# A change to a kernel

A Trainium2 kernel in raw Bass. Each change is traced through the code before it is run; then its result is given, and at the end why.

## The inputs

From the reference program:

~~~python
D_MODEL = 1024
BATCH = 1
SEQ = 512
DEPTH = 1
CONV_WIDTH = D_MODEL // 2
CONV_K = 3
GLA_HEADS = 4
GLA_DV = (D_MODEL // 2) // GLA_HEADS
GLA_DK = GLA_DV // 2
GLA_K = GLA_HEADS * GLA_DK
GLA_V = GLA_HEADS * GLA_DV
GLA_GATE_RANK = 16
GLA_TAU = 16.0
GLA_CHUNK = 64
MIX_WIDTH = CONV_WIDTH + GLA_V
IN_COLS = 3 * CONV_WIDTH + 2 * GLA_K + 2 * GLA_V + GLA_GATE_RANK
PEER_HEADS = 8
PEER_N_KEYS = 128
PEER_N_EXPERTS = PEER_N_KEYS * PEER_N_KEYS
PEER_TOPK = 16
PEER_QDIM = 256
PEER_HALF = PEER_QDIM // 2
PEER_BLOCK = 128
LN_EPS = 1e-5
RMS_EPS = 1e-6
kernel_name = "hybrid_conv_gla_peer_deepnorm_adaln"
_drawn_inputs = setup_inputs
def setup_inputs(seed: int = 0) -> dict:
    key = jax.random.key(seed)
    ks = jax.random.split(key, 20)
    beta = (8.0 * DEPTH) ** -0.25
    f32 = jnp.float32
    nrm = lambda k, shape, s: (jax.random.normal(k, shape, f32) * s)
    return {
        "x": nrm(ks[0], (BATCH, SEQ, D_MODEL), 1.0),
        "c": nrm(ks[1], (BATCH, D_MODEL), 1.0),
        "w_mod": nrm(ks[2], (D_MODEL, 6 * D_MODEL), 0.5 * D_MODEL ** -0.5),
        "b_mod": nrm(ks[3], (6 * D_MODEL,), 0.02),
        "w_in": nrm(ks[4], (D_MODEL, IN_COLS), D_MODEL ** -0.5),
        "conv_w": nrm(ks[5], (CONV_K, CONV_WIDTH), CONV_K ** -0.5),
        "gla_gate_up": nrm(ks[6], (GLA_GATE_RANK, GLA_K), GLA_GATE_RANK ** -0.5),
        "gla_gate_bias": nrm(ks[7], (GLA_K,), 0.1),
        "gla_norm_g": 1.0 + nrm(ks[8], (GLA_V,), 0.02),
        "w_out": nrm(ks[9], (MIX_WIDTH, D_MODEL), beta * MIX_WIDTH ** -0.5),
        "ln1_g": 1.0 + nrm(ks[10], (D_MODEL,), 0.02),
        "ln1_b": nrm(ks[11], (D_MODEL,), 0.02),
        "peer_wq": nrm(ks[12], (D_MODEL, PEER_HEADS * PEER_QDIM), D_MODEL ** -0.5),
        "peer_subkeys": nrm(ks[13], (PEER_HEADS, 2, PEER_N_KEYS, PEER_HALF), PEER_HALF ** -0.5),
        "peer_u": nrm(ks[14], (PEER_N_EXPERTS, D_MODEL), D_MODEL ** -0.5),
        "peer_v": nrm(ks[15], (PEER_N_EXPERTS, D_MODEL), beta),
        "ln2_g": 1.0 + nrm(ks[16], (D_MODEL,), 0.02),
        "ln2_b": nrm(ks[17], (D_MODEL,), 0.02),
    }
def setup_inputs(seed=0):
    import zlib
    import numpy as np
    out = dict(_drawn_inputs(seed))
    spreads = {}
    factors = {'gla_norm_g': 3.039, 'ln2_g': 2.868, 'ln2_b': 2.874}
    for name, (base, spread) in spreads.items():
        noise = np.random.default_rng([zlib.crc32(name.encode()), seed]).standard_normal(out[name].shape)
        drawn = base * np.exp(spread * noise) if base else spread * noise
        out[name] = __import__('jax').numpy.asarray(drawn.astype(out[name].dtype))
    for name, factor in factors.items():
        out[name] = (out[name] * factor).astype(out[name].dtype)
    return out
~~~

## The kernel

This version passes the check below. Parts that the changes do not touch are left out, as marked.

~~~python
from contextlib import ExitStack
import concourse.bass as bass
from concourse import mybir
F32 = mybir.dt.float32
U32 = mybir.dt.uint32
ALU = mybir.AluOpType
ACT = mybir.ActivationFunctionType
P = 128
LN_EPS = 1e-5
RMS_EPS = 1e-6
GLA_TAU = 16.0
CHUNK = 64
TOPK = 16
RING = 8
STEP = 2
LOWEST = -3.0e38
def build(nc, x, c, w_mod, b_mod, w_in, conv_w, gla_gate_up, gla_gate_bias, gla_norm_g, w_out,
          ln1_g, ln1_b, peer_wq, peer_subkeys, peer_u, peer_v, ln2_g, ln2_b, out):
    _, SEQ, D = x.shape
    KC = D // P
    NB = SEQ // P
    CW = conv_w.shape[1]
    CC = CW // P
    RANK, GK = gla_gate_up.shape
    GV = gla_norm_g.shape[0]
    GH = GV // P
    GP = GK // P
    DK = GK // GH
    NCH = SEQ // CHUNK
    HEADS, _, NKEYS, HALF = peer_subkeys.shape
    QD = 2 * HALF
    NG = HEADS * NB
    ALPHA = 2.0 ** 0.25
    assert NB == 4 and HALF == P and NKEYS == P
    ctx = ExitStack()
    with ctx:
        def sb(name, shape, dt=F32):
            return ctx.enter_context(nc.sbuf_tensor(name, shape, dt))
        def psum(name):
            return ctx.enter_context(nc.psum_tensor(name, [P, 1024], F32))
        def sem(name):
            return ctx.enter_context(nc.semaphore(name))
        u_ring = sb("u_ring", [P, RING, D])
        v_ring = sb("v_ring", [P, RING, D])
        x_sb = sb("x_sb", [P, NB, D])
# ... lines 46 to 48 left out
        rows = sb("rows", [P, 6 * D])
        mid = sb("mid", [P, 6656])
# ... lines 51 to 68 left out
        k_ = mid[:, 1024:2048].rearrange("p (c t) -> p c t", c=GP)
        v_ = mid[:, 2048:4096].rearrange("p (b e) -> p b e", b=NB)
        r_ = mid[:, 4096:6144].rearrange("p (h t) -> p h t", h=GH)
        glr = mid[0:RANK, 6144:6656]
        gx0, gx1, gx2 = (gx[:, 1024 * i:1024 * (i + 1)] for i in range(3))
        restart = misc[:, SEQ:2 * SEQ]
# ... lines 75 to 78 left out
        sq = gx1.rearrange("p (i t) -> p i t", i=2)
        rms = gx2.rearrange("p (i t) -> p i t", i=2)
        diag = mid[:, 0:2048].rearrange("p (s t) -> p s t", s=TOPK)
        ln_t = mid[:, 2048:3072]
        fold_tmp = mixT[:, KC - 2:KC, :].rearrange("p k t -> p (k t)")
        qT = mid[:, 4096:5120].rearrange("p (a t) -> p a t", a=2)
        sk_sb = misc[:, 0:2 * HALF].rearrange("p (a n) -> p a n", a=2)
        skT = misc[:, 2 * HALF:4 * HALF].rearrange("p (a n) -> p a n", a=2)
# ... lines 87 to 125 left out
        idx = sb("idx", [P, NB, TOPK], U32)
        mod_cols = rows[:, 0:2 * D]
        lng, lnb = rows[:, 0:D], rows[:, D:2 * D]
# ... lines 129 to 131 left out
        yps = [pa, pb]
        sps = [pd[:, 512 * i:512 * i + 256].rearrange("p (a n) -> p a n", a=2) for i in range(2)]
        s_par = sem("params_landed")
        s_bmod = sem("b_mod_landed")
# ... lines 136 to 139 left out
        s_ln2r = sem("ln2_rows_landed")
        s_wo = sem("w_out_landed")
        s_wq = sem("wq_landed")
        s_u = [sem(f"u_landed{i}") for i in range(RING)]
        s_v = [sem(f"v_landed{i}") for i in range(RING)]
        s_out = sem("out_stored")
        s_const = sem("constants_made")
        s_zero = sem("rows_zeroed")
# ... lines 148 to 177 left out
        s_x1 = sem("x1_ready")
        s_wop = sem("w_out_product_in_psum")
        s_lv = sem("ln_variance_ready")
        s_ls = sem("ln_std_ready")
        s_lnz = sem("w_out_product_read")
# ... lines 183 to 188 left out
        s_qe = sem("query_ready")
# ... lines 190 to 193 left out
        s_idx = sem("idx_ready")
        s_dot = sem("dot_done")
# ... lines 196 to 198 left out
        s_vu = sem("v_rows_used")
        s_yr = sem("y_read")
        s_fin = sem("result_ready")
        WT = 256
# ... lines 203 to 225 left out
        before = [max((m for m in range(j) if job_bank[m] == job_bank[j]), default=None) for j in range(len(jobs))]
        first_job = [min(j for j, job in enumerate(jobs) if job[0] == n) for n in range(len(tiles))]
        last_job = [max(j for j, job in enumerate(jobs) if job[0] == n) for n in range(len(tiles))]
        MT = 3 * KC
        def mod_tile(i):
            return (i, 0) if i < KC else ((i - KC) // 2, 2 * D * (1 + (i - KC) % 2))
        block = ctx.enter_context(nc.Block())
        @block.sync
        def _(sp):
            sp.dma_start(prow[0:8, :], c.rearrange("a (k p) -> (a k) p", p=P)).then_inc(s_par, 16)
            sp.dma_start(prow[8:10, :], gla_gate_bias.rearrange("(k p) -> k p", p=P)).then_inc(s_par, 16)
            sp.dma_start(prow[10:14, :], gla_norm_g.rearrange("(k p) -> k p", p=P)).then_inc(s_par, 16)
            sp.dma_start(prow[14:26, :], conv_w.rearrange("j (k p) -> (j k) p", p=P)).then_inc(s_par, 16)
            sp.wait_ge(s_zero, 1)
            sp.dma_start(rows[0:1, :], b_mod.rearrange("(a n) -> a n", a=1)).then_inc(s_bmod, 16)
            def load_mod(i):
                k, col = mod_tile(i)
                if i >= 4:
                    sp.wait_ge(s_mu, i - 3)
                sp.dma_start(m_ring[:, i % 4, :], w_mod[k * P:(k + 1) * P, col:col + 2 * D]).then_inc(s_m[i % 4], 16)
            def load_win(n):
                if n >= 4:
                    sp.wait_ge(s_job, last_job[n - 4] + 1)
                col = WT * tiles[n]
                width = min(WT, w_in.shape[1] - col)
                sp.dma_start(w_ring[:, n % 4, :, 0:width],
                             w_in[:, col:col + width].rearrange("(k p) c -> p k c", p=P)).then_inc(s_w[n % 4], 16)
            for i in range(4):
                load_mod(i)
            sp.dma_start(x_sb[:, :, :], x[0].rearrange("(b p) d -> p b d", p=P)).then_inc(s_x, 16)
            for i in range(4, KC):
                load_mod(i)
            sp.dma_start(gate_up[:, :], gla_gate_up).then_inc(s_wq, 16)
# ... lines 259 to 261 left out
            for n in range(4, len(tiles)):
# ... lines 263 to 267 left out
                if n == 7:
                    sp.wait_ge(s_mce, 1)
                    sp.dma_start(lng, ln1_g.partition_broadcast(P)).then_inc(s_lnr, 16)
                    sp.dma_start(lnb, ln1_b.partition_broadcast(P)).then_inc(s_lnr, 16)
                if n == 9:
                    sp.wait_ge(s_mu, MT)
                    sp.dma_start(wout[:, :, :], w_out.rearrange("(k p) n -> p k n", p=P)).then_inc(s_wo, 16)
            sp.wait_ge(s_o, GH)
            sp.dma_start(wq_sb[:, :, :], peer_wq[:, 0:QD].rearrange("(k p) c -> p k c", p=P)).then_inc(s_wq, 16)
            sp.dma_start(sk_sb, peer_subkeys[0].rearrange("a n d -> n a d")).then_inc(s_wq, 16)
            sp.wait_ge(s_x1, NB)
            sp.dma_start(lng, ln2_g.partition_broadcast(P)).then_inc(s_ln2r, 16)
            sp.dma_start(lnb, ln2_b.partition_broadcast(P)).then_inc(s_ln2r, 16)
            with sp.Fori(1, HEADS) as h:
                sp.wait_ge(s_ske, h)
                sp.dma_start(wq_sb[:, :, :], peer_wq[:, bass.ds(h * QD, QD)].rearrange("(k p) c -> p k c", p=P)).then_inc(s_wq, 16)
                sp.dma_start(sk_sb, peer_subkeys[bass.ds(h, 1)].rearrange("o a n d -> n (o a) d")).then_inc(s_wq, 16)
            for b in range(NB):
                sp.wait_ge(s_fin, b + 1)
                sp.dma_start(out[0, b * P:(b + 1) * P, :], x_sb[:, b, :]).then_inc(s_out, 16)
            sp.wait_ge(s_out, 16 * NB)
        @block.gpsimd
        def _(pool):
            nc.gpsimd.memset(rows[:, :], 0.0).then_inc(s_zero, 1)
            nc.gpsimd.memset(ident[:, :], 0.0)
            nc.gpsimd.memset(ones[:, :], 1.0)
            nc.gpsimd.memset(causal[:, :], 1.0)
            nc.gpsimd.memset(restart, 1.0)
            nc.gpsimd.iota(seq16[:, :], [[1, TOPK]], base=0, channel_multiplier=0,
                           allow_small_or_imprecise_dtypes=True)
            pool.drain()
            nc.gpsimd.affine_select(out=ident[:, :], in_=ident[:, :], compare_op=ALU.not_equal, fill=1.0,
                                    base=0, pattern=[[-1, P]], channel_multiplier=1)
            nc.gpsimd.affine_select(out=causal[:, :], in_=causal[:, :], compare_op=ALU.is_ge, fill=0.0,
                                    base=0, pattern=[[1, P]], channel_multiplier=-1)
            nc.gpsimd.memset(restart.rearrange("p (n t) -> p n t", t=CHUNK)[:, :, 0:1], 0.0)
            pool.drain()
            nc.gpsimd.memset(causal[0:CHUNK, CHUNK:P], 0.0).then_inc(s_const, 1)
            def gather(ring, table, idx_col, landed):
                pool.indirect_dma_start(ring, None, table[:, :],
                                        bass.IndirectOffsetOnAxis(ap=idx_col, axis=0)).then_inc(landed, 16)
            def slot(h, b, g, u=True, v=True):
                first = isinstance(g, int) and g < 2
                if u:
                    pool.wait_ge(s_idx, g + 1)
                    pool.nop(nofuse=True)
                for s in range(TOPK):
                    if u and s % STEP == 0 and not (g is 0 and s < RING):
                        pool.wait_ge(s_dot, 16 * g + s + STEP - RING)
                        pool.nop(nofuse=True)
                    if u:
                        gather(u_ring[:, s % RING, :], peer_u, idx[:, b, s:s + 1], s_u[s % RING])
                    if v and s == 0 and first:
                        pool.wait_ge(s_wop, NB)
                        pool.nop(nofuse=True)
                    if v and s % STEP == 0 and not (first and s < RING):
                        pool.wait_ge(s_vu, 16 * (g - 1) + s + STEP - RING)
                        pool.nop(nofuse=True)
                    if v:
                        gather(v_ring[:, s % RING, :], peer_v, idx[:, (b - 1) % NB, s:s + 1], s_v[s % RING])
            def times(dst, a, b):
                return nc.gpsimd.tensor_tensor(dst, a, b, ALU.mult)
            def plus(dst, a, b):
                return nc.gpsimd.tensor_tensor(dst, a, b, ALU.add)
            pool.wait_ge(s_rbe, 8)
            pool.wait_ge(s_lnr, 32)
            times(fold_tmp, lnb, scale2)
            pool.drain()
            plus(shift2, shift2, fold_tmp)
            times(scale2, scale2, lng).then_inc(s_fold, 1)
            pool.wait_ge(s_wo, 16)
            for k in range(KC):
                times(wout[:, k, :], wout[:, k, :], gate1).then_inc(s_wg, 1)
            def x1(b):
                pool.wait_ge(s_h2, b + 1)
                times(x_sb[:, b, :], x_sb[:, b, :], lng)
                pool.drain()
                plus(x_sb[:, b, :], x_sb[:, b, :], lnb).then_inc(s_x1, 1)
            x1(0)
            x1(1)
            for b in range(NB):
                slot(0, b, b, v=b > 0)
                if b < 2:
                    x1(b + 2)
            with pool.Fori(1, HEADS) as h:
                for b in range(NB):
                    slot(h, b, h * NB + b)
            slot(HEADS, 0, NG, u=False)
        @block.scalar
        def _(act):
            def copy(dst, src):
                return nc.scalar.activation(dst, src, ACT.Copy)
            act.wait_ge(s_colps, 1)
            copy(pcol[:, 0:26], bank[6][:, 0:26])
# ... lines 362 to 373 left out
            def mod_rows():
                for j in range(8):
                    act.wait_ge(s_rb, j + 1)
                    plus = 0.0 if j // 2 == 1 else 1.0
                    nc.scalar.activation(rows[:, 2 * D + 512 * j:2 * D + 512 * (j + 1)], bank[6 + j % 2],
                                         ACT.Identity, bias=plus).then_inc(s_rbe, 1)
            def gate_logs():
                zz = gx0.rearrange("p (c t) -> p c t", c=GP)
                for i in range(GP):
                    act.wait_ge(s_z, i + 1)
                    nc.scalar.activation(zz[:, i, :], bank[4 + i], ACT.Identity, bias=pcol[:, 8 + i:9 + i])
                act.drain()
                nc.scalar.activation(gx1, gx0, ACT.Abs)
                act.drain()
                nc.scalar.activation(gx1, gx1, ACT.Exp, scale=-1.0)
                act.drain()
                nc.scalar.activation(gx1, gx1, ACT.Ln, bias=1.0).then_inc(s_gs, 1)
            def gate_exps():
                act.wait_ge(s_gv, 1)
                nc.scalar.activation(gx0, gx1, ACT.Exp, scale=1.0 / GLA_TAU).then_inc(s_gs, 1)
                act.wait_ge(s_gv, 2)
                nc.scalar.activation(gx2, gx2, ACT.Exp, scale=1.0 / GLA_TAU).then_inc(s_gs, 1)
                nc.scalar.activation(gx1, gx1, ACT.Exp, scale=-1.0 / GLA_TAU).then_inc(s_gs, 1)
# ... lines 397 to 413 left out
            def square(hd):
                act.wait_ge(s_o, hd + 1)
                nc.scalar.activation(sq[:, hd % 2, :], bank[4 + hd % 2], ACT.Square).then_inc(s_sq, 1)
            def root(hd):
                act.wait_ge(s_msv, hd + 1)
                nc.scalar.activation(rms[:, hd % 2, :], rms[:, hd % 2, :], ACT.Sqrt).then_inc(s_rt, 1)
# ... lines 420 to 441 left out
            root(3)
            def ln_root(n):
                act.wait_ge(s_lv, n)
                nc.scalar.activation(std, mv[:, 1:2], ACT.Sqrt).then_inc(s_ls, 1)
            def copy_subkeys(h):
                act.wait_ge(s_skp, h + 1)
                copy(skT[:, :, :].rearrange("p a n -> p (a n)"), pc[:, 0:2 * NKEYS]).then_inc(s_ske, 1)
            def turned(b):
                act.wait_ge(s_tp, b + 1)
                copy(hT[:, :, b * P:(b + 1) * P],
                     pc[:, :].rearrange("p (k t) -> p k t", k=KC)).then_inc(s_tpe, 1)
            def query(b):
                act.wait_ge(s_qp, b + 1)
                copy(qT[:, :, b * P:(b + 1) * P],
                     pc[:, :].rearrange("p (a t) -> p a t", a=2)[:, :, 0:P]).then_inc(s_qe, 1)
            def softmax_top(g, par):
                act.wait_ge(s_top, g + 1)
                nc.scalar.activation(expo[:, par, :], top[:, par, :], ACT.Exp, bias=ntop[:, par, :],
                                     accum_out=esum[:, par, :]).then_inc(s_exp, 1)
            def slot(h, b, g, more=True, first=False):
                if first:
                    ln_root(2)
                    turned(1)
                    ln_root(3)
                    query(1)
                if more:
                    softmax_top(g + 1, (b + 1) % 2)
                if first:
                    turned(2)
                    ln_root(4)
                    query(2)
                    turned(3)
                    query(3)
                act.wait_ge(s_dot, 16 * g + 16)
                nc.scalar.activation(act_[:, b % 2, :], dots[:, b % 2, :], ACT.Gelu).then_inc(s_gel, 1)
                act.wait_ge(s_coef, g + 1)
                for s in range(TOPK):
                    if not first:
                        act.wait_ge(s_vu, 16 * (g - 1) + s + 1)
                    nc.scalar.activation(diag[:, s, :], ident[:, :], ACT.Copy,
                                         scale=coef[:, b % 2, s:s + 1]).then_inc(s_diag, 1)
            def next_head(h):
                act.wait_ge(s_qp, NB + h)
                copy(qT[:, :, :].rearrange("p a t -> p (a t)"), pc[:, :]).then_inc(s_qe, 1)
                copy_subkeys(h)
            ln_root(1)
            copy_subkeys(0)
            turned(0)
            query(0)
            softmax_top(0, 0)
            for b in range(NB):
                slot(0, b, b, first=b == 0)
                if b == 1:
                    next_head(1)
            with act.Fori(1, HEADS - 1) as h:
                for b in range(NB):
                    slot(h, b, h * NB + b)
                    if b == 1:
                        next_head(h + 1)
            for b in range(NB):
                slot(HEADS - 1, b, NG - NB + b, more=b < NB - 1)
                if b > 0:
                    ln_root(NB + b)
            ln_root(2 * NB)
        @block.vector
        def _(dve):
            dve.wait_ge(s_col, 1)
            dve.wait_ge(s_bmod, 16)
            for i in range(MT):
                k, col = mod_tile(i)
                dve.wait_ge(s_m[i % 4], 16 * (i // 4 + 1))
                acc = rows[:, col:col + 2 * D]
                nc.vector.scalar_tensor_tensor(out=acc, in0=m_ring[:, i % 4, :], scalar=siluc[:, k:k + 1],
                                               in1=acc, op0=ALU.mult, op1=ALU.add).then_inc(s_mu, 1)
# ... lines 516 to 538 left out
            def conv_job(j):
                _, kind, i = jobs[j]
                dve.wait_ge(s_job, j + 1)
                src = bank[job_bank[j]]
                if kind == "ch":
                    at_cc = next(m for m, job in enumerate(jobs) if job[1:] == ("cc", i))
                    dve.wait_ge(s_ja, read_by[at_cc][1])
                    nc.vector.tensor_tensor(uconv[:, i, :], src, cgate[:, i, :], ALU.mult).then_inc(s_jv, 1)
                    return
                y = mixT[:, i, :]
                tap = [pcol[:, 14 + CC * t + i:15 + CC * t + i] for t in range(3)]
                dve.drain()
                nc.vector.tensor_scalar(y, uconv[:, i, :], tap[2], None, ALU.mult)
                dve.drain()
                for back in (1, 2):
                    nc.vector.scalar_tensor_tensor(out=y[:, back:SEQ], in0=uconv[:, i, 0:SEQ - back],
                                                   scalar=tap[2 - back], in1=y[:, back:SEQ],
                                                   op0=ALU.mult, op1=ALU.add)
                    dve.drain()
                nc.vector.tensor_tensor(y, y, src, ALU.mult).then_inc(s_jv, 1)
            ebt = gx0.rearrange("p (c t) -> p c t", c=GP)
            def states(i):
                dve.wait_ge(s_kv, i + 1)
                kv = pb[:, :].rearrange("p (o n e) -> p n o e", o=2, e=P)
                nc.vector.tensor_copy(state[i][:, 0, :], kv[:, 0, 0, :])
                dve.drain()
                for n in range(1, NCH - 1):
                    last = nc.vector.scalar_tensor_tensor(
                        out=state[i][:, n, :], in0=state[i][:, n - 1, :],
                        scalar=ebt[:, i, CHUNK * n + CHUNK - 1:CHUNK * (n + 1)], in1=kv[:, n // 2, n % 2, :],
                        op0=ALU.mult, op1=ALU.add)
                    dve.drain() if n < NCH - 2 else last.then_inc(s_st, 1)
            def mask(hd):
                dve.wait_ge(s_at, hd + 1)
                if hd >= 2:
                    dve.wait_ge(s_o, hd - 1)
                keep = causal[:, :].bitcast(U32).unsqueeze(1).to_broadcast((P, NB, P))
                nc.vector.copy_predicated(attn[:, hd % 2], keep,
                                          bank[6 + hd % 2].rearrange("p (b t) -> p b t", b=NB)).then_inc(s_am, 1)
            def normalise(hd):
                dve.wait_ge(s_ms, hd + 1)
                nc.vector.tensor_scalar(rms[:, hd % 2, :], bank[2 + hd % 2], 1.0 / P, RMS_EPS,
                                        ALU.mult, ALU.add).then_inc(s_msv, 1)
                dve.wait_ge(s_rt, hd + 1)
                nc.vector.reciprocal(rms[:, hd % 2, :], rms[:, hd % 2, :])
                dve.drain()
                y = mixT[:, CC + hd, :]
                nc.vector.tensor_tensor(y, bank[4 + hd % 2], rms[:, hd % 2, :], ALU.mult)
                dve.drain()
                nc.vector.scalar_tensor_tensor(out=y, in0=y, scalar=pcol[:, 10 + hd:11 + hd], in1=r_[:, hd, :],
                                               op0=ALU.mult, op1=ALU.mult).then_inc(s_mix, 1)
# ... lines 590 to 604 left out
            normalise(3)
            for j in range(conv + 8, conv + 12):
                conv_job(j)
            def standardise(n, dst):
                for i in range(2):
                    nc.vector.bn_stats(stats[:, i, :], ln_t[:, 512 * i:512 * (i + 1)])
                dve.drain()
                nc.vector.bn_aggr(mv, stats)
                dve.drain()
                nc.vector.tensor_scalar(mv[:, 1:2], mv[:, 1:2], LN_EPS, None, ALU.add).then_inc(s_lv, 1)
                dve.wait_ge(s_ls, n)
                nc.vector.reciprocal(rstd, std)
                dve.drain()
                nc.vector.tensor_scalar(dst, ln_t, mv[:, 0:1], rstd, ALU.subtract, ALU.mult)
                dve.drain()
            def front(b):
                dve.wait_ge(s_wop, b + 1)
                nc.vector.scalar_tensor_tensor(out=ln_t, in0=x_sb[:, b, :], scalar=ALPHA, in1=yps[(b + 1) % 2][:, :],
                                               op0=ALU.mult, op1=ALU.add).then_inc(s_lnz, 1)
                dve.drain()
                standardise(b + 1, x_sb[:, b, :])
                nc.vector.tensor_tensor(h2[:, b, :], x_sb[:, b, :], scale2, ALU.mult)
                dve.drain()
                nc.vector.tensor_tensor(h2[:, b, :], h2[:, b, :], shift2, ALU.add).then_inc(s_h2, 1)
            def top16(values, best_, where, rest_):
                nc.vector.max(best_[:, 0:8], values)
                dve.drain()
                nc.vector.max_index(where[:, 0:8], best_[:, 0:8], values)
                last = nc.vector.match_replace(out=rest_, in_to_replace=best_[:, 0:8], in_values=values,
                                               imm_value=LOWEST)
                dve.drain()
                nc.vector.max(best_[:, 8:16], rest_)
                dve.drain()
                nc.vector.max_index(where[:, 8:16], best_[:, 8:16], rest_)
                return last
            def select(g, b):
                par = b % 2
                dve.wait_ge(s_sc, g + 1)
                dve.nop(nofuse=True)
                for p in range(2):
                    last = top16(sps[par][:, p, :], best[:, p, :], besti[:, p, :], rest[:, p, :])
                last.then_inc(s_scr, 1)
                dve.drain()
                nc.vector.tensor_tensor(cand, best[:, 0, :].unsqueeze(2).to_broadcast((P, TOPK, TOPK)),
                                        best[:, 1, :].unsqueeze(1).to_broadcast((P, TOPK, TOPK)), ALU.add)
                nc.vector.tensor_copy(bestf, besti)
                dve.drain()
                top16(cand.rearrange("p a b -> p (a b)"), top[:, par, :], pos, cand2.rearrange("p a b -> p (a b)"))
                nc.vector.tensor_scalar(ntop[:, par, :], top[:, par, 0:1], -1.0, None, ALU.mult).then_inc(s_top, 1)
                dve.drain()
                nc.vector.tensor_scalar(part[:, :, 0], pos, 4, None, ALU.logical_shift_right)
                nc.vector.tensor_scalar(part[:, :, 1], pos, TOPK - 1, None, ALU.bitwise_and)
                dve.drain()
                nc.vector.tensor_copy(partf, part)
                dve.drain()
                whole = (P, TOPK, 2, TOPK)
                nc.vector.tensor_tensor(pick, seq16[:, :].unsqueeze(1).unsqueeze(1).to_broadcast(whole),
                                        partf.unsqueeze(3).to_broadcast(whole), ALU.is_equal)
                dve.drain()
                nc.vector.tensor_tensor(pick, pick, bestf.unsqueeze(1).to_broadcast(whole), ALU.mult)
                dve.drain()
                nc.vector.tensor_reduce(keys, pick, mybir.AxisListType.X, ALU.add)
                dve.drain()
                nc.vector.scalar_tensor_tensor(out=idx[:, b, :], in0=keys[:, :, 0], scalar=float(NKEYS),
                                               in1=keys[:, :, 1], op0=ALU.mult, op1=ALU.add).then_inc(s_idx, 1)
                dve.drain()
            def add_y(g, b, into_new):
                dve.wait_ge(s_vu, 16 * g + 16)
                y = yps[b % 2][:, :]
                if into_new:
                    nc.vector.tensor_copy(yacc[:, b, :], y).then_inc(s_yr, 1)
                else:
                    nc.vector.tensor_tensor(yacc[:, b, :], yacc[:, b, :], y, ALU.add).then_inc(s_yr, 1)
            def dot(b, g, s):
                dve.wait_ge(s_u[s % RING], 16 * (2 * g + s // RING + 1))
                row = u_ring[:, s % RING, :]
                nc.vector.tensor_tensor_reduce(out=row, in0=row, in1=h2[:, b, :], scale=1.0, scalar=0.0,
                                               op0=ALU.mult, op1=ALU.add,
                                               accum_out=dots[:, b % 2, s:s + 1]).then_inc(s_dot, 1)
            def weights(b, g):
                dve.wait_ge(s_exp, g + 1)
                nc.vector.reciprocal(rsum, esum[:, b % 2, :])
                dve.drain()
                dve.wait_ge(s_gel, g + 1)
                nc.vector.scalar_tensor_tensor(out=coef[:, b % 2, :], in0=act_[:, b % 2, :], scalar=rsum,
                                               in1=expo[:, b % 2, :], op0=ALU.mult, op1=ALU.mult).then_inc(s_coef, 1)
            def slot(h, b, g, more=True):
                if more:
                    select(g + 1, (b + 1) % NB)
                for s in range(TOPK):
                    dot(b, g, s)
                weights(b, g)
            def finish(b):
                dve.wait_ge(s_x1, b + 1)
                dve.drain()
                nc.vector.tensor_tensor(ln_t, yacc[:, b, :], gate2, ALU.mult)
                dve.drain()
                nc.vector.scalar_tensor_tensor(out=ln_t, in0=x_sb[:, b, :], scalar=ALPHA, in1=ln_t,
                                               op0=ALU.mult, op1=ALU.add)
                dve.drain()
                standardise(NB + b + 1, ln_t)
                nc.vector.tensor_tensor(ln_t, ln_t, lng, ALU.mult)
                dve.drain()
                nc.vector.tensor_tensor(x_sb[:, b, :], ln_t, lnb, ALU.add).then_inc(s_fin, 1)
            front(0)
            dve.drain()
            select(0, 0)
            front(1)
            for s in range(RING):
                dot(0, 0, s)
            front(2)
            for s in range(RING, TOPK):
                dot(0, 0, s)
            select(1, 1)
            front(3)
            weights(0, 0)
            for b in range(1, NB):
                slot(0, b, b)
                add_y(b - 1, b - 1, True)
            nc.vector.memset(yacc[:, NB - 1, :], 0.0)
            dve.drain()
            with dve.Fori(1, HEADS - 1) as h:
                for b in range(NB):
                    g = h * NB + b
                    slot(h, b, g)
                    add_y(g - 1, (b - 1) % NB, False)
            dve.wait_ge(s_ln2r, 32)
            for b in range(NB):
                g = NG - NB + b
# ... lines 734 to 740 left out
        def _(pe):
# ... lines 742 to 757 left out
            def mod_rows():
                pe.wait_ge(s_mu, MT)
                for j in range(8):
                    if j >= 2:
                        pe.wait_ge(s_rbe, j - 1)
                    nc.tensor.matmul(bank[6 + j % 2], ones[:, :], rows[:, 2 * D + 512 * j:2 * D + 512 * (j + 1)],
                                     start=True, stop=True).then_inc(s_rb, 1)
            def gates():
                pe.wait_ge(s_wq, 16)
                pe.wait_ge(s_ja, 1)
                for i in range(GP):
                    nc.tensor.matmul(bank[4 + i], gate_up[:, i * P:(i + 1) * P], glr, start=True,
                                     stop=True).then_inc(s_z, 1)
            def project(j):
                n, kind, i = jobs[j]
# ... lines 773 to 793 left out
            def turn_keys():
                pe.wait_ge(s_gv, 3)
                kl = gx2.rearrange("p (c t) -> p c t", c=GP)
                for i in range(GP):
                    for b in range(NB):
                        mm = nc.tensor.transpose(bank[4 + i][:, b * P:(b + 1) * P], kl[:, i, b * P:(b + 1) * P],
                                                 ident[:, :])
                    mm.then_inc(s_klp, 1)
# ... lines 802 to 818 left out
            def scores_of(hd):
                i, lo = hd // 2, DK * (hd % 2)
                if hd >= 2:
                    pe.wait_ge(s_am, hd - 1)
                for b in range(NB):
                    mm = nc.tensor.matmul(bank[6 + hd % 2][:, b * P:(b + 1) * P],
                                          k_[lo:lo + DK, i, b * P:(b + 1) * P],
                                          q_[lo:lo + DK, i, b * P:(b + 1) * P], start=True, stop=True)
                mm.then_inc(s_at, 1)
# ... lines 828 to 844 left out
            def mean_square(hd):
                pe.wait_ge(s_sq, hd + 1)
                if hd < 2:
                    pe.wait_ge(s_st, GP)
                else:
                    pe.wait_ge(s_msv, hd - 1)
                nc.tensor.matmul(bank[2 + hd % 2], ones[:, :], sq[:, hd % 2, :], start=True, stop=True).then_inc(s_ms, 1)
            for j in range(n_attn):
                project(j)
# ... lines 854 to 882 left out
            for j in range(conv + 8, conv + 12):
                project(j)
            def scores(g, b):
                if not (isinstance(g, int) and g < 2):
                    pe.wait_ge(s_scr, g - 1)
                for p in range(2):
                    mm = nc.tensor.matmul(sps[b % 2][:, p, :], qT[:, p, b * P:(b + 1) * P], skT[:, p, :],
                                          start=True, stop=True)
                mm.then_inc(s_sc, 1)
            def subkeys(h):
                pe.wait_ge(s_wq, 16 * (2 * h + 3))
                for p in range(2):
                    mm = nc.tensor.transpose(pc[:, NKEYS * p:NKEYS * (p + 1)], sk_sb[:, p, :], ident[:, :])
                mm.then_inc(s_skp, 1)
            def mix(b, halves=(0, 1)):
                if b >= 2:
                    pe.wait_ge(s_lnz, b - 1)
                for half in halves:
                    for n, k in enumerate([*range(CC, KC), *range(CC)]):
                        if b == 0 and half == 0 and n == 0:
                            pe.wait_ge(s_mix, GH)
                            pe.wait_ge(s_jv, counts["v"] - 2)
                        if b == 0 and half == 0 and n == KC - 2:
                            pe.wait_ge(s_jv, counts["v"])
                        if b == 0 and half == 0:
                            pe.wait_ge(s_wg, k + 1)
                        mm = nc.tensor.matmul(yps[(b + 1) % 2][:, 512 * half:512 * (half + 1)], mixT[:, k, b * P:(b + 1) * P],
                                              wout[:, k, 512 * half:512 * (half + 1)], start=n == 0, stop=n == KC - 1)
                if 1 in halves:
                    mm.then_inc(s_wop, 1)
            def front(b):
                pe.wait_ge(s_h2, b + 1)
                if b > 0:
                    pe.wait_ge(s_qe, b)
                for k in range(KC):
                    mm = nc.tensor.transpose(pc[:, k * P:(k + 1) * P], h2[:, b, k * P:(k + 1) * P], ident[:, :])
                mm.then_inc(s_tp, 1)
                pe.wait_ge(s_tpe, b + 1)
                for p in range(2):
                    for k in range(KC):
                        mm = nc.tensor.matmul(pc[:, 512 * p:512 * p + P], wq_sb[:, k, p * P:(p + 1) * P],
                                              hT[:, k, b * P:(b + 1) * P], start=k == 0, stop=k == KC - 1)
                mm.then_inc(s_qp, 1)
                pe.wait_ge(s_qe, b + 1)
                scores(b, b)
            def next_query(h, p):
                if p == 0:
                    pe.wait_ge(s_wq, 16 * (2 * h + 3))
                    pe.wait_ge(s_ske, h)
                for k in range(KC):
                    mm = nc.tensor.matmul(pc[:, 512 * p:512 * (p + 1)], wq_sb[:, k, p * P:(p + 1) * P],
                                          hT[:, k, :], start=k == 0, stop=k == KC - 1)
                if p == 1:
                    mm.then_inc(s_qp, 1)
                    pe.wait_ge(s_qe, NB + h)
                    subkeys(h)
            def weigh(g, b):
                if not (isinstance(g, int) and g < 2):
                    pe.wait_ge(s_yr, g - 1)
                for s in range(TOPK):
                    pe.wait_ge(s_diag, 16 * g + s + 1)
                    pe.wait_ge(s_v[s % RING], 16 * (2 * g + s // RING + 1))
                    for half in range(2):
                        mm = nc.tensor.matmul(yps[b % 2][:, 512 * half:512 * (half + 1)], diag[:, s, :],
                                              v_ring[:, s % RING, 512 * half:512 * (half + 1)],
                                              start=s == 0, stop=s == TOPK - 1)
                    mm.then_inc(s_vu, 1)
            mix(0)
            subkeys(0)
            mix(1, halves=(0,))
            pe.wait_ge(s_ske, 1)
            front(0)
            mix(1, halves=(1,))
            mix(2)
            front(1)
            mix(3)
            front(2)
            front(3)
            for b in range(1, NB):
                if b == 2:
                    pe.wait_ge(s_ske, 2)
                if b >= 2:
                    scores(b + 2, (b + 2) % NB)
                weigh(b - 1, b - 1)
                if b == 1:
                    next_query(1, 0)
                    next_query(1, 1)
            with pe.Fori(1, HEADS - 1) as h:
                for b in range(NB):
                    g = h * NB + b
                    if b == 2:
                        pe.wait_ge(s_ske, h + 2)
                    scores(g + 2, (b + 2) % NB)
                    weigh(g - 1, (b - 1) % NB)
                    if b < 2:
                        next_query(h + 1, b)
            for b in range(NB):
                g = NG - NB + b
                if b < 2:
                    scores(g + 2, b + 2)
                weigh(g - 1, (b - 1) % NB)
            weigh(NG - 1, NB - 1)
_INS = ["x", "c", "w_mod", "b_mod", "w_in", "conv_w", "gla_gate_up", "gla_gate_bias", "gla_norm_g", "w_out",
        "ln1_g", "ln1_b", "peer_wq", "peer_subkeys", "peer_u", "peer_v", "ln2_g", "ln2_b"]
def kernel(**inputs):
# ... lines 988 to 992 left out
    for name in _INS:
        a = np.ascontiguousarray(inputs[name])
        arrays[f"in_{name}"] = a
        args.append(nc.dram_tensor(f"in_{name}", a.shape, mybir.dt.from_np(a.dtype), kind="ExternalInput").ap())
    args.append(nc.dram_tensor("out_0", inputs["x"].shape, F32, kind="ExternalOutput").ap())
# ... lines 998 to 1001 left out
~~~

## The check

Each version is built for the chip and then run in the instruction-level simulator with its race detector on. The run must end, and the outputs must be finite and agree with the reference within bounds. A version can fail by a data race, a semaphore race, a deadlock, NaN or inf, wrong values, a read of memory that it has not written, or a refusal by the build. The simulator fills memory that was never written with NaN and refuses most reads of bytes that still belong to an earlier tile.

## Change 1, to the kernel above

~~~diff
--- before.py
+++ after.py
@@ -79,7 +79,7 @@
         sq = gx1.rearrange("p (i t) -> p i t", i=2)
         rms = gx2.rearrange("p (i t) -> p i t", i=2)
         diag = mid[:, 0:2048].rearrange("p (s t) -> p s t", s=TOPK)
-        ln_t = mid[:, 2048:3072]
+        ln_ts = [mid[:, 2048:3072], mid[:, 5120:6144]]
         fold_tmp = mixT[:, KC - 2:KC, :].rearrange("p k t -> p (k t)")
         qT = mid[:, 4096:5120].rearrange("p (a t) -> p a t", a=2)
         sk_sb = misc[:, 0:2 * HALF].rearrange("p (a n) -> p a n", a=2)
@@ -236,8 +236,6 @@
             sp.dma_start(prow[8:10, :], gla_gate_bias.rearrange("(k p) -> k p", p=P)).then_inc(s_par, 16)
             sp.dma_start(prow[10:14, :], gla_norm_g.rearrange("(k p) -> k p", p=P)).then_inc(s_par, 16)
             sp.dma_start(prow[14:26, :], conv_w.rearrange("j (k p) -> (j k) p", p=P)).then_inc(s_par, 16)
-            sp.wait_ge(s_zero, 1)
-            sp.dma_start(rows[0:1, :], b_mod.rearrange("(a n) -> a n", a=1)).then_inc(s_bmod, 16)
             def load_mod(i):
                 k, col = mod_tile(i)
                 if i >= 4:
@@ -252,6 +250,8 @@
                              w_in[:, col:col + width].rearrange("(k p) c -> p k c", p=P)).then_inc(s_w[n % 4], 16)
             for i in range(4):
                 load_mod(i)
+            sp.wait_ge(s_zero, 1)
+            sp.dma_start(rows[0:1, :], b_mod.rearrange("(a n) -> a n", a=1)).then_inc(s_bmod, 16)
             sp.dma_start(x_sb[:, :, :], x[0].rearrange("(b p) d -> p b d", p=P)).then_inc(s_x, 16)
             for i in range(4, KC):
                 load_mod(i)
@@ -306,8 +306,11 @@
             def gather(ring, table, idx_col, landed):
                 pool.indirect_dma_start(ring, None, table[:, :],
                                         bass.IndirectOffsetOnAxis(ap=idx_col, axis=0)).then_inc(landed, 16)
+            def gather_u(b, s):
+                gather(u_ring[:, s % RING, :], peer_u, idx[:, b, s:s + 1], s_u[s % RING])
+            def gather_v(b, s):
+                gather(v_ring[:, s % RING, :], peer_v, idx[:, b, s:s + 1], s_v[s % RING])
             def slot(h, b, g, u=True, v=True):
-                first = isinstance(g, int) and g < 2
                 if u:
                     pool.wait_ge(s_idx, g + 1)
                     pool.nop(nofuse=True)
@@ -316,15 +319,12 @@
                         pool.wait_ge(s_dot, 16 * g + s + STEP - RING)
                         pool.nop(nofuse=True)
                     if u:
-                        gather(u_ring[:, s % RING, :], peer_u, idx[:, b, s:s + 1], s_u[s % RING])
-                    if v and s == 0 and first:
-                        pool.wait_ge(s_wop, NB)
-                        pool.nop(nofuse=True)
-                    if v and s % STEP == 0 and not (first and s < RING):
+                        gather_u(b, s)
+                    if v and s % STEP == 0:
                         pool.wait_ge(s_vu, 16 * (g - 1) + s + STEP - RING)
                         pool.nop(nofuse=True)
                     if v:
-                        gather(v_ring[:, s % RING, :], peer_v, idx[:, (b - 1) % NB, s:s + 1], s_v[s % RING])
+                        gather_v((b - 1) % NB, s)
             def times(dst, a, b):
                 return nc.gpsimd.tensor_tensor(dst, a, b, ALU.mult)
             def plus(dst, a, b):
@@ -343,12 +343,28 @@
                 times(x_sb[:, b, :], x_sb[:, b, :], lng)
                 pool.drain()
                 plus(x_sb[:, b, :], x_sb[:, b, :], lnb).then_inc(s_x1, 1)
+            slot(0, 0, 0, v=False)
+            pool.wait_ge(s_wop, NB)
+            pool.nop(nofuse=True)
+            for s in range(RING):
+                gather_v(0, s)
+            pool.wait_ge(s_idx, 2)
+            pool.nop(nofuse=True)
+            for s in range(TOPK):
+                if s % STEP == 0:
+                    pool.wait_ge(s_dot, 16 + s + STEP - RING)
+                    pool.nop(nofuse=True)
+                gather_u(1, s)
+                if s < RING:
+                    if s % STEP == 0:
+                        pool.wait_ge(s_vu, s + STEP)
+                        pool.nop(nofuse=True)
+                    gather_v(0, s + RING)
             x1(0)
             x1(1)
-            for b in range(NB):
-                slot(0, b, b, v=b > 0)
-                if b < 2:
-                    x1(b + 2)
+            for b in range(2, NB):
+                slot(0, b, b)
+                x1(b)
             with pool.Fori(1, HEADS) as h:
                 for b in range(NB):
                     slot(h, b, h * NB + b)
@@ -458,28 +474,21 @@
                 act.wait_ge(s_top, g + 1)
                 nc.scalar.activation(expo[:, par, :], top[:, par, :], ACT.Exp, bias=ntop[:, par, :],
                                      accum_out=esum[:, par, :]).then_inc(s_exp, 1)
-            def slot(h, b, g, more=True, first=False):
-                if first:
-                    ln_root(2)
-                    turned(1)
-                    ln_root(3)
-                    query(1)
-                if more:
-                    softmax_top(g + 1, (b + 1) % 2)
-                if first:
-                    turned(2)
-                    ln_root(4)
-                    query(2)
-                    turned(3)
-                    query(3)
+            def gelu(b, g):
                 act.wait_ge(s_dot, 16 * g + 16)
                 nc.scalar.activation(act_[:, b % 2, :], dots[:, b % 2, :], ACT.Gelu).then_inc(s_gel, 1)
+            def diagonals(b, g):
                 act.wait_ge(s_coef, g + 1)
                 for s in range(TOPK):
-                    if not first:
+                    if g is not 0:
                         act.wait_ge(s_vu, 16 * (g - 1) + s + 1)
                     nc.scalar.activation(diag[:, s, :], ident[:, :], ACT.Copy,
                                          scale=coef[:, b % 2, s:s + 1]).then_inc(s_diag, 1)
+            def slot(b, g, more=True):
+                if more:
+                    softmax_top(g + 1, (b + 1) % 2)
+                gelu(b, g)
+                diagonals(b, g)
             def next_head(h):
                 act.wait_ge(s_qp, NB + h)
                 copy(qT[:, :, :].rearrange("p a t -> p (a t)"), pc[:, :]).then_inc(s_qe, 1)
@@ -489,17 +498,28 @@
             turned(0)
             query(0)
             softmax_top(0, 0)
-            for b in range(NB):
-                slot(0, b, b, first=b == 0)
+            ln_root(2)
+            gelu(0, 0)
+            ln_root(3)
+            turned(1)
+            query(1)
+            diagonals(0, 0)
+            softmax_top(1, 1)
+            ln_root(4)
+            for b in range(2, NB):
+                turned(b)
+                query(b)
+            for b in range(1, NB):
+                slot(b, b)
                 if b == 1:
                     next_head(1)
             with act.Fori(1, HEADS - 1) as h:
                 for b in range(NB):
-                    slot(h, b, h * NB + b)
+                    slot(b, h * NB + b)
                     if b == 1:
                         next_head(h + 1)
             for b in range(NB):
-                slot(HEADS - 1, b, NG - NB + b, more=b < NB - 1)
+                slot(b, NG - NB + b, more=b < NB - 1)
                 if b > 0:
                     ln_root(NB + b)
             ln_root(2 * NB)
@@ -605,7 +625,7 @@
             normalise(3)
             for j in range(conv + 8, conv + 12):
                 conv_job(j)
-            def standardise(n, dst):
+            def standardise(n, ln_t, dst):
                 for i in range(2):
                     nc.vector.bn_stats(stats[:, i, :], ln_t[:, 512 * i:512 * (i + 1)])
                 dve.drain()
@@ -617,15 +637,18 @@
                 dve.drain()
                 nc.vector.tensor_scalar(dst, ln_t, mv[:, 0:1], rstd, ALU.subtract, ALU.mult)
                 dve.drain()
+            def add_x(b):
+                dve.wait_ge(s_wop, b + 1)
+                nc.vector.scalar_tensor_tensor(out=ln_ts[b % 2], in0=x_sb[:, b, :], scalar=ALPHA,
+                                               in1=yps[(b + 1) % 2][:, :],
+                                               op0=ALU.mult, op1=ALU.add).then_inc(s_lnz, 1)
+                dve.drain()
             def front(b):
-                dve.wait_ge(s_wop, b + 1)
-                nc.vector.scalar_tensor_tensor(out=ln_t, in0=x_sb[:, b, :], scalar=ALPHA, in1=yps[(b + 1) % 2][:, :],
-                                               op0=ALU.mult, op1=ALU.add).then_inc(s_lnz, 1)
-                dve.drain()
-                standardise(b + 1, x_sb[:, b, :])
+                standardise(b + 1, ln_ts[b % 2], x_sb[:, b, :])
                 nc.vector.tensor_tensor(h2[:, b, :], x_sb[:, b, :], scale2, ALU.mult)
                 dve.drain()
                 nc.vector.tensor_tensor(h2[:, b, :], h2[:, b, :], shift2, ALU.add).then_inc(s_h2, 1)
+                dve.drain()
             def top16(values, best_, where, rest_):
                 nc.vector.max(best_[:, 0:8], values)
                 dve.drain()
@@ -695,6 +718,7 @@
                     dot(b, g, s)
                 weights(b, g)
             def finish(b):
+                ln_t = ln_ts[b % 2]
                 dve.wait_ge(s_x1, b + 1)
                 dve.drain()
                 nc.vector.tensor_tensor(ln_t, yacc[:, b, :], gate2, ALU.mult)
@@ -702,23 +726,31 @@
                 nc.vector.scalar_tensor_tensor(out=ln_t, in0=x_sb[:, b, :], scalar=ALPHA, in1=ln_t,
                                                op0=ALU.mult, op1=ALU.add)
                 dve.drain()
-                standardise(NB + b + 1, ln_t)
+                standardise(NB + b + 1, ln_t, ln_t)
                 nc.vector.tensor_tensor(ln_t, ln_t, lng, ALU.mult)
                 dve.drain()
                 nc.vector.tensor_tensor(x_sb[:, b, :], ln_t, lnb, ALU.add).then_inc(s_fin, 1)
+            add_x(0)
             front(0)
-            dve.drain()
             select(0, 0)
+            add_x(1)
             front(1)
-            for s in range(RING):
+            for s in range(TOPK):
                 dot(0, 0, s)
+            weights(0, 0)
+            add_x(2)
+            add_x(3)
             front(2)
-            for s in range(RING, TOPK):
-                dot(0, 0, s)
             select(1, 1)
             front(3)
-            weights(0, 0)
-            for b in range(1, NB):
+            for s in range(RING):
+                dot(1, 1, s)
+            select(2, 2)
+            for s in range(RING, TOPK):
+                dot(1, 1, s)
+            weights(1, 1)
+            add_y(0, 0, True)
+            for b in range(2, NB):
                 slot(0, b, b)
                 add_y(b - 1, b - 1, True)
             nc.vector.memset(yacc[:, NB - 1, :], 0.0)
@@ -936,10 +968,10 @@
                     mm.then_inc(s_qp, 1)
                     pe.wait_ge(s_qe, NB + h)
                     subkeys(h)
-            def weigh(g, b):
+            def weigh(g, b, experts=range(TOPK)):
                 if not (isinstance(g, int) and g < 2):
                     pe.wait_ge(s_yr, g - 1)
-                for s in range(TOPK):
+                for s in experts:
                     pe.wait_ge(s_diag, 16 * g + s + 1)
                     pe.wait_ge(s_v[s % RING], 16 * (2 * g + s // RING + 1))
                     for half in range(2):
@@ -954,19 +986,20 @@
             front(0)
             mix(1, halves=(1,))
             mix(2)
+            mix(3)
             front(1)
-            mix(3)
+            pe.wait_ge(s_lnz, NB)
+            weigh(0, 0, range(RING))
             front(2)
             front(3)
-            for b in range(1, NB):
+            weigh(0, 0, range(RING, TOPK))
+            next_query(1, 0)
+            next_query(1, 1)
+            for b in range(2, NB):
                 if b == 2:
                     pe.wait_ge(s_ske, 2)
-                if b >= 2:
-                    scores(b + 2, (b + 2) % NB)
+                scores(b + 2, (b + 2) % NB)
                 weigh(b - 1, b - 1)
-                if b == 1:
-                    next_query(1, 0)
-                    next_query(1, 1)
             with pe.Fori(1, HEADS - 1) as h:
                 for b in range(NB):
                     g = h * NB + b
~~~

### Trace

1. The diff in order.
   - `ln_t` (mid 2048:3072) becomes `ln_ts`, with a second buffer at mid 5120:6144.
   - SP: the `s_zero` wait and the `b_mod` load move after four `load_mod` calls.
   - Pool: `gather_u` and `gather_v` are named. `slot` loses `first` and its `s_wop` wait. Slots 0 and 1 are written out, `x1(0)` and `x1(1)` move after them, and `x1(b)` for b = 2, 3 moves after `slot(0, b, b)`.
   - ACT: `slot` is split into `gelu` and `diagonals`, and the head-0 order changes.
   - DVE: `add_x` is split from `front`, `standardise` takes its source, and the head-0 order changes.
   - PE: `weigh` takes `experts`. `mix(3)` precedes `front(1)`, a wait `s_lnz >= NB` is added, `weigh(0, 0)` is split around `front(2)` and `front(3)`, and `next_query(1, *)` follows its second half.

2. Does the second buffer overlap live data? Mid 5120:6144 is `r_` for heads 2 and 3. `qT` ends at 5120, `diag` at 2048, and `glr` starts at 6144. The reader of `r_` is `normalise` on DVE, and `normalise(3)` precedes every `add_x` on that queue with drains between. `add_x(1)` also waits `s_wop >= 2`, behind PE's wait `s_mix >= GH`. No conflict.

3. The `b_mod` move: `load_mod(0..3)` has no `s_mu` wait, and DVE's first accumulate still waits `s_bmod` 16. SP reaches the load without needing DVE. The write to `rows[0:1]` still follows `s_zero`.

4. PSUM reuse around the mixes. `mix(2)` writes pb after `s_lnz >= 1`; `mix(3)` writes pa after `s_lnz >= 2`, which `add_x(1)` supplies. `add_x(1)` needs `s_wop` 2 from `mix(1, halves=(1,))`, earlier on PE. `weigh(0, 0)` overwrites pa, last read by `add_x(3)`; the new `pe.wait_ge(s_lnz, NB)` orders that, and covers `add_x(2)` on pb for `weigh(1, 1)` too. The group left open in pa across `front(2)` and `front(3)` meets only pc and pd writes, so the accumulate bits of its banks survive (the Trainium skill's PSUM page ties clearing to the bank written).

5. Head-0 progress, first part.
   - DVE `select(0,0)` needs `s_sc` 1 from PE `front(0)`.
   - DVE `front(1)` needs `ln_root(2)`, which sits after `softmax_top(0, 0)` on ACT.
   - Pool's slot 0 then gathers u: s = 0..7 free, s = 8 waits `s_dot >= 2`, s = 14 waits 8. Sixteen dots finish and `gelu(0, 0)` runs.
   - `weights(0,0)`, `add_x(2)` and `add_x(3)` run, since `mix(3)` is before `front(1)`.
   - `front(2)` meets `ln_root(3)`. ACT then runs `turned(1)` and `query(1)`, `s_sc` reaches 2, and `select(1,1)` runs.
   - ACT `diagonals(0,0)` and `softmax_top(1,1)` run, then `ln_root(4)` meets DVE `front(3)`.

6. Does the hand-written Pool stretch for g = 1 proceed? `gather_v(0, 0..7)` follow `s_wop >= 4`. PE's first half of `weigh(0,0)` raises `s_vu` to 8. Pool waits `s_vu >= 2, 4, 6, 8` at s = 0, 2, 4, 6, each satisfied. Its u waits are `s_dot >= 10` at s = 0, 18 at s = 8 and 24 at s = 14; DVE's dots 0..7 of block 1 bring 24. PE `front(2)` and `front(3)` need `s_h2` 3 and 4, and `turned`/`query` for 2 and 3, all reachable after `ln_root(4)`. Their scores wait `s_scr` 1 and 2, given by two selects. PE then does experts 8..15 with `s_v` at 32, and `s_vu` reaches 16. This stretch closes.

7. Pool now does `x1(0)` and `x1(1)`: `s_h2` is 4, so `s_x1` becomes 2. Next is `slot(0, 2, 2)`. Its u waits are `16*2 + s + 2 - 8`: 26 at s = 0, 32 at s = 6, 34 at s = 8. Its v waits are `16*1 + s + 2 - 8`: 10, 12, 14, 16 at s = 0, 2, 4, 6, then 18 at s = 8 and 24 at s = 14. A value of 18 needs two experts of `weigh(1, 1)`.

8. Who needs `s_x1`? SP: `sp.wait_ge(s_x1, NB)` stands before the ln2 row loads and before the `Fori` that loads head 1's `wq_sb` and `sk_sb`. So head 1's loads need `s_x1` = 4, meaning both `x1(2)` and `x1(3)`. In the new order `x1(2)` comes after the whole of `slot(0, 2, 2)`, and `x1(3)` after `slot(0, 3, 3)`, whose last v wait is 32 + 14 + 2 - 8 = 40.

9. Where is PE then? After `weigh(0, 0, range(RING, TOPK))` comes `next_query(1, 0)`, whose first line is `pe.wait_ge(s_wq, 16 * (2 * h + 3))`, that is 80. The printed increments before the `Fori` are `gate_up` 16, `wq_sb` 16 and `sk_sb` 16, total 48, matching `subkeys(0)`'s wait of 48. The remaining 32 come only from the `Fori`'s h = 1 trip. `weigh(1, 1)` is later in PE program order, in the loop at b = 2.

10. Can any other path break this? The cycle is: PE waits `s_wq` 80; SP waits `s_x1` 4 and holds 2; Pool waits `s_vu` 18 and sees 16; only PE raises `s_vu`. Could Pool have reached `x1(2)` first? Each queue runs its waits in program order, and v gather 8 of slot 2 precedes it. Did the old code have this edge? There `x1(2)` followed slot 0 and `x1(3)` followed `slot(0, 1, 1)`, whose greatest v wait was 14 + 2 - 8 = 8, met by `weigh(0, 0)` before `next_query`. The move of `x1` behind slots 2 and 3 makes the cycle.

11. A race before that point? `diag` writes for g = 0 need `s_coef`, far behind the mixes. `softmax_top(2, 0)` overwrites `expo` parity 0 after ACT has waited `s_coef` 1, so DVE's read is over. `select(2,2)` rewrites `top` parity 0 after DVE waited `s_exp` 1. The u gathers no longer wait `s_h2` 2; the old wait still let them overlap `mix(2)` and `mix(3)`, so `wout` was not guarded by it. The aliases of `u_ring` are partly left out; the printed lines show no new collision. The overwrite of `wq_sb` for head 1 never starts.

12. Weighing: the three-way wait among PE, SP and Pool does not depend on timing and occurs on every schedule, in head 0 after sixteen `s_vu` increments. The other new accesses close. The forecast is a hang.

Verdict before the run: it deadlocks (chance of passing: 3 in 100).

### Result

The version deadlocked.

~~~text
DeadlockException: Deadlock detected!
simulate(): machine quiescent with 24 timeline(s) still parked — deadlock:
  core 0 I-135: parked on SemWait { wait: SyncWait { sync_type: semaphore, id: 164, ant_name: Some("x1_ready"), wait_mode: sem_ge_imm, wait_value: Some(4), wait_reg: None }, receive_overhead_ns: 0 }
  core 0 I-1542: parked on SemWait { wait: SyncWait { sync_type: semaphore, id: 174, ant_name: Some("query_in_psum"), wait_mode: sem_ge_imm, wait_value: Some(5), wait_reg: None }, receive_overhead_ns: 8 }
  core 0 I-2647: parked on SemWait { wait: SyncWait { sync_type: semaphore, id: 116, ant_name: Some("u_landed1"), wait_mode: sem_ge_imm, wait_value: Some(96), wait_reg: None }, receive_overhead_ns: 7 }
[cut]
~~~

## Trying a fix

Steps 8 to 10 found this. SP's `x1_ready` 4 is its ln2-row wait; `query_in_psum` 5 is likely ACT's `next_head(1)`; `u_landed1` 96 is dot g = 2, s = 9, behind Pool's `s_vu` 18. Other lines are cut. `x1(2)` and `x1(3)` must precede slot 2.

~~~diff
--- before.py
+++ after.py
@@ -361,9 +361,8 @@
                         pool.nop(nofuse=True)
                     gather_v(0, s + RING)
-            x1(0)
-            x1(1)
+            for b in range(NB):
+                x1(b)
             for b in range(2, NB):
                 slot(0, b, b)
-                x1(b)
             with pool.Fori(1, HEADS) as h:
                 for b in range(NB):
~~~

Pool's u wait for 24 dots already follows DVE's `front(3)`, so `s_h2` is 4 and all four `x1` calls proceed. SP then brings `s_wq` to 80 and PE reaches `weigh(1, 1)`. Slot counts stay unchanged, and `lng` is still reloaded only after `s_x1` 4. The remaining risk is an alias in left-out lines: earlier u gathers, or select scratch overlapping `ln_ts[1]` between `add_x(3)` and `front(3)`. Chance of passing: 85 in 100.

The patched version failed with a data race.

~~~text
RaceCondition: Single-core race (core 0)
WRITE(wq_sb) without proper synchronization with prior op READ(wq_sb) which is PE instruction #564, but this WRITE is only synchronized with PE instructions through #525. The current op is SDMA packets on HWDGE queue of SP (qSPDynamicHW) engines 0,1,2,3,4,5,6,7,8,9,10,11,12,13,14,15 (#51 on engine 0).
Prior Instruction I-4241 :  PE Matmult out=[dt.float32@pc_set:[[1024, 128], [1, 128]]] in=[dt.float32@hT_set+2432:[[4096, 128], [1, 128]], dt.float32@wq_sb_set+1024:[[2048, 128], [1, 128]]] start_tensor_calc=False stop_tensor_calc=False tile_size=(128, 128) tile_position=(0, 0) 
[cut]
~~~

### A second try, on top of the first

The deadlock is gone, but the first patch fell short: it removed an ordering that SP needed. The WRITE of `wq_sb` is head 1's load in SP's `Fori`. The prior READ, at `hT` offset 2432 = 4*512 + 3*128 and `wq_sb` offset 1024, is `front(3)`'s projection of block 3, k = 4, p = 0. SP's `s_ske` 1 follows only `subkeys(0)`. Originally `x1(3)` followed `slot(0, 1, 1)`, whose `s_vu` 8 came after `front(3)`. Now all `x1` calls need only `s_h2` 4, which precedes that projection. The rest of the message is cut. SP must wait until all four head-0 queries are computed. `front(3)` raises `s_qp` to 4 on its last read of `wq_sb`. Later heads are safe: `s_ske` h follows `subkeys(h - 1)`, which stands after that head's query.

~~~diff
--- before.py
+++ after.py
@@ -279,4 +279,5 @@
             sp.dma_start(lng, ln2_g.partition_broadcast(P)).then_inc(s_ln2r, 16)
             sp.dma_start(lnb, ln2_b.partition_broadcast(P)).then_inc(s_ln2r, 16)
+            sp.wait_ge(s_qp, NB)
             with sp.Fori(1, HEADS) as h:
                 sp.wait_ge(s_ske, h)
~~~

PE's last head-0 projection gives `s_qp` 4 before its `s_wq` 80 wait and without help from SP, so no cycle returns. The next increment, to 5, needs the load that SP issues after this wait, so the semaphore cannot race. Every head-0 read of `wq_sb` then precedes the write. An alias in left-out lines, first exposed by the reordering, remains the main risk. Chance of passing: 86 in 100.

The patched version passed the check.

The check passes and no race is reported; the patched version was not run on a chip. It cures both faults, giving up `x1(2)` and `x1(3)` behind slots 2 and 3. Try 1's "must precede slot 2" is too strong: before the v wait at s = 8 suffices to end the deadlock. Try 2's "need only `s_h2` 4" omits Pool's earlier `s_dot` 24 and `s_vu` 8. The alias risks and "likely" `next_head(1)` guessed at left-out lines.

## Why change 1 failed

A semaphore wait holds everything later on its queue; the rule is from the code. The old largest v wait ahead of `x1(3)`, 8, was met before `next_query`. In the old code, with `weigh(0, 0)` after `front(3)` on PE, that same wait put SP's overwrite of `wq_sb` behind `front(3)`; change 1 moves the first half of `weigh(0, 0)`, which meets it, before `front(3)`, so a repair that puts `x1(3)` ahead of slot 2 must order the overwrite behind the last reader in some other way, as the wait on `s_qp` does. A chip would hang too in the failing version (not run).

The trace in hindsight. The forecast was right, and by the real cause. Steps 7 to 9 decided it, and they hold; step 10 closed the cycle and gave the right contrast. Step 11 is too strong in placing `s_coef` far behind the mixes: `weights(0, 0)` precedes `add_x(2)` on DVE, so only `mix(0)` and `mix(1)` are ordered before it, and this has no part in the hang. The 48 of step 9 counts printed increments and fits the wait in `subkeys(0)`. Step 10 used the old order of `x1(3)` only for progress; with `weigh(0, 0)` after `front(3)` it also protected `wq_sb`, and the race after the first try shows that this protection is gone once the first half of `weigh(0, 0)` precedes `front(3)`. The `u_ring` aliases in step 11 rested on left-out lines; the patched version keeps those gathers and passes the simulator's race check.

To carry over. When an increment is moved on one queue, list every wait on that semaphore and what stands behind each wait on its own queue. If it moves later, check that nothing now ahead of the increment needs that work, counting the semaphore values at the first slot that blocks. If it moves earlier, check which reads and writes its old place had kept ahead of that work.
